# A change to a kernel

A Trainium2 kernel in Tile for eight cores. Each change is traced through the code before it is run; then its result is given, and at the end why.

## The inputs

From the reference program:

~~~python
D_MODEL = 2048
BATCH = 1
SEQ = 512
DEPTH = 1
CHUNK = 64
PLE_DIM = 256
DN_HEADS = 16
DN_HEAD_DIM = 128
DN_WIDTH = DN_HEADS * DN_HEAD_DIM
SHORT_CONV = 4
CONV_CH = D_MODEL
CONV_KERNEL = 31
N_BRANCHES = 2
EPS = 1e-6
IN_SIZES = (3 * DN_WIDTH,
            DN_WIDTH,
            DN_HEADS,
            DN_HEADS,
            2 * CONV_CH,
            CONV_CH,
            N_BRANCHES * D_MODEL)
IN_COLS = sum(IN_SIZES)
kernel_name = "hybrid_gdn_conformer_streaming_block"
_drawn_inputs = setup_float32
def setup_float32(seed: int = 0) -> dict:
    key = jax.random.key(0)
    ks = jax.random.split(key, 24)
    f32 = jnp.float32
    nrm = lambda k, shape, s: jax.random.normal(k, shape, f32) * s
    gain = lambda k, shape: 1.0 + 0.05 * jax.random.normal(k, shape, f32)
    dt = jnp.exp(jax.random.uniform(ks[7], (DEPTH, DN_HEADS), f32, np.log(1e-3), np.log(1e-1)))
    return {
        "x": nrm(ks[0], (BATCH, SEQ, D_MODEL), 1.0),
        "p": nrm(ks[1], (DEPTH, BATCH, SEQ, PLE_DIM), 1.0),
        "g_pre": gain(ks[2], (DEPTH, D_MODEL)),
        "w_in": nrm(ks[3], (DEPTH, D_MODEL, IN_COLS), D_MODEL ** -0.5),
        "b_gate": nrm(ks[4], (DEPTH, N_BRANCHES * D_MODEL), 0.02),
        "w_conv_qkv": nrm(ks[5], (DEPTH, SHORT_CONV, 3 * DN_WIDTH), SHORT_CONV ** -0.5),
        "a_log": jnp.log(jax.random.uniform(ks[6], (DEPTH, DN_HEADS), f32, 1.0, 16.0)),
        "dt_bias": dt + jnp.log(-jnp.expm1(-dt)),
        "g_dn_out": gain(ks[8], (DEPTH, DN_HEAD_DIM)),
        "w_dw": nrm(ks[9], (DEPTH, CONV_KERNEL, CONV_CH), CONV_KERNEL ** -0.5),
        "b_dw": nrm(ks[10], (DEPTH, CONV_CH), 0.02),
        "ln_g": gain(ks[11], (DEPTH, CONV_CH)),
        "ln_b": nrm(ks[12], (DEPTH, CONV_CH), 0.02),
        "w_br_a": nrm(ks[13], (DEPTH, DN_WIDTH, D_MODEL), DN_WIDTH ** -0.5),
        "w_br_b": nrm(ks[14], (DEPTH, CONV_CH, D_MODEL), CONV_CH ** -0.5),
        "w_out": nrm(ks[15], (DEPTH, D_MODEL, D_MODEL), D_MODEL ** -0.5),
        "g_post": gain(ks[16], (DEPTH, D_MODEL)),
        "w_ple_gate": nrm(ks[17], (DEPTH, D_MODEL, D_MODEL), D_MODEL ** -0.5),
        "w_ple_proj": nrm(ks[18], (DEPTH, PLE_DIM, D_MODEL), PLE_DIM ** -0.5),
        "g_ple": gain(ks[19], (DEPTH, D_MODEL)),
    }
def setup_float32(seed=0):
    import zlib
    import numpy as np
    out = dict(_drawn_inputs(seed))
    spreads = {}
    factors = {'b_gate': 8.0, 'b_dw': 4.292, 'ln_g': 3.024, 'ln_b': 8.0}
    for name, (base, spread) in spreads.items():
        noise = np.random.default_rng([zlib.crc32(name.encode()), seed]).standard_normal(out[name].shape)
        drawn = base * np.exp(spread * noise) if base else spread * noise
        out[name] = __import__('jax').numpy.asarray(drawn.astype(out[name].dtype))
    for name, factor in factors.items():
        out[name] = (out[name] * factor).astype(out[name].dtype)
    return out
def setup_inputs():
    return {k: jnp.asarray(v).astype(jnp.bfloat16) for k, v in setup_float32(0).items()}
~~~

## The kernel

This version passes the check below.

~~~python
import numpy as np
import ml_dtypes
from concourse import mybir, bass
import concourse.tile as tile
BF = mybir.dt.bfloat16
F32 = mybir.dt.float32
I32 = mybir.dt.int32
ACTF = mybir.ActivationFunctionType
ALU = mybir.AluOpType
G8 = [list(range(8))]
D = 2048
S = 512
KT = 16
EPS = 1e-6
ALL = ("core_a", "core_b", "hbm")
SEG = dict(q=0, k=2048, v=4096, za=6144, b=8192, a=8208, g1=8224, g2=10272, zb=12320, ga=14368, gb=16416)
def input_shard_spec():
    return {
        "a_log": (None, ALL),
        "dt_bias": (None, ALL),
        "w_dw": (None, None, ALL),
        "b_dw": (None, ALL),
        "ln_g": (None, ALL),
        "ln_b": (None, ALL),
        "w_br_a": (None, None, ALL),
        "w_br_b": (None, None, ALL),
        "w_out": (None, None, ALL),
        "g_post": (None, ALL),
        "w_ple_gate": (None, None, ALL),
        "w_ple_proj": (None, None, ALL),
        "g_ple": (None, ALL),
    }
def _consts():
    i = np.arange(128)
    eye = np.eye(128)
    U = (i[:, None] <= i[None, :]).astype(np.float64)
    Mneg = np.where(i[None, :] < i[:, None], -30000.0, 0.0)
    cols = [eye, U, Mneg]
    for l in range(7):
        B = 1 << l
        first = np.array([c for c in range(128) if (c // B) % 2 == 0])
        m = np.zeros((128, 64))
        for n, c in enumerate(first):
            blk = c // (2 * B)
            rows = np.arange(blk * 2 * B + B, blk * 2 * B + 2 * B)
            m[rows, n] = -1.0
        cols.append(m)
    m = np.zeros((128, 64))
    for n, c in enumerate(range(1, 128, 2)):
        m[c - 1, n] = -1.0
    cols.append(m)
    return np.concatenate(cols, axis=1).astype(ml_dtypes.bfloat16)
def kernel(tc, ins, outs):
    nc = tc.nc
    out = outs[0]
    V, A, PE, PL, SP = nc.vector, nc.scalar, nc.tensor, nc.gpsimd, nc.sync
    ctab = nc.inline_tensor(_consts(), name="ctab")
    NCON = 128 * 3 + 64 * 8
    from contextlib import ExitStack
    es = ExitStack()
    with es:
        P = es.enter_context(tc.sbuf_pool(name="main", bufs=1))
        WP = es.enter_context(tc.sbuf_pool(name="wp", bufs=6))
        dl_cm = tc.sbuf_pool(name="dl", bufs=1)
        DL = dl_cm.__enter__()
        TP = es.enter_context(tc.sbuf_pool(name="tmp", bufs=2, side="right"))
        early_cm = tc.sbuf_pool(name="early", bufs=1, side="right")
        E = early_cm.__enter__()
        PA = es.enter_context(tc.psum_pool(name="pacc", bufs=2))
        PD = es.enter_context(tc.psum_pool(name="pd", bufs=6))
        def acc(name="acc"):
            return PA.tile([128, 512], F32, name=name, tag="acc")
        def pd(shape, dt=F32, name="pd"):
            return PD.tile(shape, dt, name=name, tag="pd")
        pid = nc.sync.partition_id()
        w_in = ins["w_in"]
        vr16 = P.tile([16, 128], BF, name="vr16")
        vr = P.tile([64, 256], BF, name="vr")
        V.memset(vr[:], 0.0)
        con = P.tile([128, NCON], BF, name="con")
        al = P.tile([128, 2], BF, name="al")
        dtb = P.tile([128, 2], BF, name="dtb")
        gple = P.tile([128, 256], BF, name="gple")
        gpo = P.tile([128, 256], BF, name="gpo")
        wab = P.tile([128, KT, 4], BF, name="wab")
        xt = [E.tile([128, D], BF, name=f"x{c}", tag=f"x{c}") for c in range(4)]
        def loadx(c):
            SP.dma_start(out=xt[c][:], in_=ins["x"][0, c * 128:(c + 1) * 128, :])
        def loadw(name):
            t = WP.tile([128, KT, 256], BF, name=f"w_{name}", tag="w")
            SP.dma_start(out=t[:], in_=w_in[0, :, bass.ds(pid * 256 + SEG[name], 256)].rearrange("(k p) c -> p k c", p=128))
            return t
        loadx(0)
        SP.dma_start(out=vr16[:], in_=ins["g_pre"].rearrange("o (k p) -> (o k) p", p=128))
        A.dma_start(out=con[:, 0:128], in_=ctab[:, 0:128])
        loadx(1)
        loadx(2)
        loadx(3)
        PL.dma_start(out=al[:], in_=ins["a_log"][0:1, :].to_broadcast([128, 2]))
        PL.dma_start(out=dtb[:], in_=ins["dt_bias"][0:1, :].to_broadcast([128, 2]))
        W = {}
        W["g2"] = WP.tile([128, KT, 256], BF, name="w_g2", tag="w")
        for z in range(2):
            SP.dma_start(out=W["g2"][:, 8 * z:8 * z + 8, :], in_=w_in[0, z * 1024:(z + 1) * 1024, bass.ds(pid * 256 + SEG["g2"], 256)].rearrange("(k p) c -> p k c", p=128))
        for n in range(3):
            SP.dma_start(out=vr[4 * n:4 * n + 4, :], in_=ins["w_conv_qkv"][0, :, bass.ds(pid * 256 + 2048 * n, 256)])
        SP.dma_start(out=vr[12:14, :], in_=ins["b_gate"].rearrange("o (g c) -> (o g) c", g=2)[:, bass.ds(pid * 256, 256)])
        W["g1"] = loadw("g1")
        with nc.allow_non_contiguous_dma(reason="two columns per core"):
            SP.dma_start(out=wab[:, :, 0:2], in_=w_in[0, :, bass.ds(pid * 2 + SEG["b"], 2)].rearrange("(k p) c -> p k c", p=128))
            SP.dma_start(out=wab[:, :, 2:4], in_=w_in[0, :, bass.ds(pid * 2 + SEG["a"], 2)].rearrange("(k p) c -> p k c", p=128))
        PL.dma_start(out=vr[17:18, 0:128], in_=ins["g_dn_out"][:, :])
        PL.dma_start(out=vr[18:49, :], in_=ins["w_dw"][0, :, :])
        PL.dma_start(out=vr[14:15, :], in_=ins["b_dw"][:, :])
        PL.dma_start(out=vr[15:16, :], in_=ins["ln_g"][:, :])
        PL.dma_start(out=vr[16:17, :], in_=ins["ln_b"][:, :])
        PL.dma_start(out=gpo[:], in_=ins["g_post"][0:1, :].to_broadcast([128, 256]))
        PL.dma_start(out=gple[:], in_=ins["g_ple"][0:1, :].to_broadcast([128, 256]))
        PL.dma_start(out=con[:, 128:], in_=ctab[:, 128:])
        for nm in ("q", "k", "v"):
            W[nm] = loadw(nm)
        I_ = con[:, 0:128]
        U_ = con[:, 128:256]
        MN = con[:, 256:384]
        mneg = [con[:, 384 + 64 * l:384 + 64 * (l + 1)] for l in range(7)]
        mU0 = con[:, 384 + 448:384 + 512]
        st_own = P.tile([128, 8], F32, name="st_own")
        ub_own = P.tile([128, 2, S], BF, name="ub_own")
        oa_own = [P.tile([128, 2, 128], BF, name=f"oao{c}") for c in range(4)]
        mx_own = [P.tile([128, 2, 128], BF, name=f"mxo{c}") for c in range(4)]
        x1_own = [P.tile([128, 2, 128], BF, name=f"x1n{c}") for c in range(4)]
        s2_own = [P.tile([128, 1], F32, name=f"s2o{c}") for c in range(4)]
        s3_own = [P.tile([128, 1], F32, name=f"s3o{c}") for c in range(4)]
        fo_own = [P.tile([128, 256], BF, name=f"foo{c}") for c in range(4)]
        cc = {}
        def open_cc(tiles):
            cm = tc.collective(replica_groups=G8, shared_outs=[t[:] for t in tiles], sems=len(tiles))
            x = cm.__enter__()
            cc["cm"], cc["x"] = cm, x
            cc["sem"] = {id(t): x.sems[n] for n, t in enumerate(tiles)}
        def close_cc():
            cc["cm"].__exit__(None, None, None)
        def gather(dst, src):
            d, s = dst[:], src[:]
            if len(s.shape) == 3:
                d = d.rearrange("p r a b -> p r (a b)")
                s = s.rearrange("p a b -> p (a b)")
            ccx, sem = cc["x"], cc["sem"][id(dst)]
            d2 = d
            if len(d.shape) == 2:
                d2 = d.rearrange("p (r f) -> p r f", r=8)
            inc = ccx.remote_dma_broadcast_einops(d2, s, remote_sem=sem, repeat="R p f -> S p R f")
            ccx.wait_inc(sem, inc, acquire=[dst[:]])
        ones = P.tile([128, 1], BF, name="ones")
        V.memset(ones[:], 1.0)
        A.preload_act_table_set("natural_log_exp_and_others")
        gv = P.tile([128, 16], F32, name="gv")
        cv = P.tile([128, 2, 64], F32, name="cv")
        wz = E.tile([128, 512], BF, name="wz")
        V.memset(wz[:], 0.0)
        pw = acc("warm")
        def warm(n):
            for _ in range(n):
                w_ = PE.matmul(pw[:], lhsT=wz[:, 0:128], rhs=wz[:], start=True, stop=True)
            return w_
        warm(8)
        ssx = P.tile([128, 4, 2], F32, name="ssx")
        rx = P.tile([128, 4], F32, name="rx")
        hT = P.tile([128, KT, S], BF, name="hT")
        epsc = P.tile([128, 1], F32, name="epsc")
        V.memset(epsc[:], EPS)
        HX = 1344
        def after(i, j):
            tc.add_manual_dep(i.ins, j.ins.name, mybir.DependencyInfo(mybir.DependencyClass.NoSync, mybir.DependencyReason.DATA), reason="engine order")
        dgs = {}
        so = {"pe": [], "v": [], "a": []}
        xs_ = {}
        def xstat(c):
            junk = E.tile([128, D], BF, name="junk", tag="junk", bufs=1)
            sq_ = A.activation(out=junk[:, 0:HX], in_=xt[c][:, 0:HX], func=ACTF.Square, accum_out=ssx[:, c, 0:1])
            st_ = V.scalar_tensor_tensor(out=junk[:, HX:], in0=xt[c][:, HX:], scalar=1.0, in1=xt[c][:, HX:], op0=ALU.mult, op1=ALU.mult, accum_out=ssx[:, c, 1:2])
            ad_ = V.tensor_tensor(out=ssx[:, c, 0:1], in0=ssx[:, c, 0:1], in1=ssx[:, c, 1:2], op=ALU.add)
            lnv = TP.tile([128, 1], F32, name="lnv")
            ln_ = A.activation(out=lnv[:], in_=ssx[:, c, 0:1], func=ACTF.Ln, scale=1.0 / D, bias=epsc[:])
            ex_ = A.activation(out=rx[:, c:c + 1], in_=lnv[:], func=ACTF.Exp, scale=-0.5)
            dg = TP.tile([128, 128], BF, name="dg")
            dg_ = V.tensor_scalar(out=dg[:], in0=I_, scalar1=rx[:, c:c + 1], scalar2=None, op0=ALU.mult)
            dgs[c] = dg
            xs_[c] = dict(sq=sq_, st=st_, ad=ad_, ln=ln_, ex=ex_, dg=dg_, T=[], pe=[], cp=[])
        def xtrans(c):
            cs = slice(c * 128, (c + 1) * 128)
            for g in range(4):
                ps = pd([128, 4, 128])
                for k in range(4):
                    kt = g * 4 + k
                    xs_[c]["pe"].append(PE.matmul(ps[:, k, :], lhsT=xt[c][:, kt * 128:(kt + 1) * 128], rhs=dgs[c][:], start=True, stop=True))
                if g != 3:
                    xs_[c]["T"].append(V.tensor_tensor(out=hT[:, g * 4:g * 4 + 4, cs], in0=ps[:], in1=gv[:, g * 4:g * 4 + 4].unsqueeze(2).to_broadcast([128, 4, 128]), op=ALU.mult))
                else:
                    for k in range(4):
                        kt = g * 4 + k
                        xs_[c]["cp"].append(A.activation(out=hT[:, kt, cs], in_=ps[:, k, :], func=ACTF.Copy, scale=gv[:, kt:kt + 1]))
            return xs_[c]["T"][-1]
        psg2 = {}
        def ghalf(nm, hf, z):
            if z == 0:
                psg2[nm, hf] = acc() if nm == "g2" else pd([128, 512])
            zs_ = slice(z * 256, z * 256 + 256)
            for kt in range(KT):
                so["pe"].append(PE.matmul(psg2[nm, hf][:, zs_], lhsT=W[nm][:, kt, hf * 128:(hf + 1) * 128], rhs=hT[:, kt, zs_], start=(kt == 0), stop=(kt == KT - 1)))
        xstat(0)
        pt = pd([128, 16], BF)
        so["pe"].append(PE.transpose(pt[:], vr16[:], con[0:16, 0:16]))
        so["pe"].append(warm(4))
        gv_ = V.tensor_copy(out=gv[:], in_=pt[:])
        xstat(1)
        xtrans(0)
        so["pe"] += xs_[0]["pe"]
        so["pe"].append(warm(3))
        xstat(2)
        xtrans(1)
        so["pe"] += xs_[1]["pe"]
        so["pe"].append(warm(8))
        xstat(3)
        xtrans(2)
        so["pe"] += xs_[2]["pe"]
        ghalf("g2", 0, 0)
        ht_i = xtrans(3)
        so["pe"] += xs_[3]["pe"]
        ghalf("g2", 1, 0)
        ghalf("g1", 0, 0)
        ghalf("g2", 0, 1)
        NSO = len(so["pe"])
        x_ = xs_
        so["v"] = [x_[0]["st"], x_[0]["ad"], gv_, x_[0]["dg"]]
        for c in range(1, 4):
            so["v"] += [x_[c]["st"], x_[c]["ad"], x_[c - 1]["T"][0], x_[c]["dg"], x_[c - 1]["T"][1], x_[c - 1]["T"][2]]
        so["v"] += x_[3]["T"]
        so["a"] = [x_[0]["sq"], x_[0]["ln"], x_[0]["ex"]]
        for c in range(1, 4):
            so["a"] += [x_[c]["sq"], x_[c]["ln"], x_[c]["ex"]] + x_[c - 1]["cp"]
        so["a"] += x_[3]["cp"]
        for eng in so:
            for p_, n_ in zip(so[eng][:-1], so[eng][1:]):
                after(n_, p_)
        ld0 = A.preload_act_table_set("exp_and_others")
        after(ld0, x_[3]["ex"])
        ths = []
        def gth(hf):
            th = E.tile([128, S], BF, name=f"th{hf}")
            th_ = A.activation(out=th[:], in_=psg2["g2", hf][:], func=ACTF.Tanh, scale=0.5)
            after(th_, ld0)
            ths.append(th)
            return th_
        gth(0)
        for hf in range(2):
            pt = pd([128, 64], BF)
            PE.transpose(pt[:], vr[:, hf * 128:(hf + 1) * 128], con[0:64, 0:64])
            after(V.tensor_copy(out=cv[:, hf, :], in_=pt[:]), ht_i)
        hbg = P.tile([128, 2, 2], F32, name="hbg")
        V.tensor_scalar(out=hbg[:], in0=cv[:, :, 12:14], scalar1=0.5, scalar2=None, op0=ALU.mult)
        hdw = P.tile([128, 2, 32], F32, name="hdw")
        V.tensor_scalar(out=hdw[:, :, 0:31], in0=cv[:, :, 18:49], scalar1=0.5, scalar2=None, op0=ALU.mult)
        V.tensor_copy(out=hdw[:, :, 31:32], in_=cv[:, :, 14:15])
        ghalf("g1", 0, 1)
        ghalf("g2", 1, 1)
        for p_, n_ in zip(so["pe"][NSO - 1:-1], so["pe"][NSO:]):
            after(n_, p_)
        th_ = gth(1)
        ld = A.preload_act_table_set("natural_log_exp_and_others")
        after(ld, th_)
        mml = []
        def proj(w, hf, halves=False):
            ps = acc()
            for z in ((0, 256), (256, 512)) if halves else ((0, 512),):
                mml.clear()
                for kt in range(KT):
                    mml.append(PE.matmul(ps[:, z[0]:z[1]], lhsT=w[:, kt, hf * 128:(hf + 1) * 128], rhs=hT[:, kt, z[0]:z[1]], start=(kt == 0), stop=(kt == KT - 1)))
            return ps
        cdiag = [E.tile([128, 12, 128], BF, name=f"cdiag{n}", tag=f"x{n}") for n in range(2)]
        for hf in range(2):
            for s_ in (1, 0, 2):
                for tp in range(4):
                    col = cv[:, hf, 4 * s_ + tp:4 * s_ + tp + 1]
                    PL.tensor_scalar(out=cdiag[hf][:, s_ * 4 + tp, :], in0=I_, scalar1=col, scalar2=None, op0=ALU.mult)
        KC = 31
        upad = DL.tile([128, 2, S + 32], BF, name="upad")
        PL.memset(upad[:, :, 0:32], 0.0)
        uc = DL.tile([128, 2, S], F32, name="uc")
        ucb = DL.tile([128, 2, S], BF, name="ucb")
        def glu(hf):
            ps1 = psg2["g1", 0] if hf == 0 else proj(W["g1"], hf)
            return V.scalar_tensor_tensor(out=upad[:, hf, 32:], in0=ths[hf][:], scalar=1.0, in1=ps1[:], op0=ALU.add, op1=ALU.mult)
        glu(0)
        psab = pd([128, 4, 4])
        for c in range(4):
            for kt in range(KT):
                PE.matmul(psab[:, c, :], lhsT=hT[:, kt, c * 128:(c + 1) * 128], rhs=wab[:, kt, :], start=(kt == 0), stop=(kt == KT - 1))
        ab = P.tile([128, 4, 4], F32, name="ab")
        V.tensor_copy(out=ab[:], in_=psab[:])
        alf = P.tile([128, 2], F32, name="alf")
        after(A.activation(out=alf[:], in_=al[:], func=ACTF.Exp), ld)
        dtf = P.tile([128, 2], F32, name="dtf")
        after(V.tensor_copy(out=dtf[:], in_=dtb[:]), ht_i)
        beta = P.tile([128, 8], F32, name="beta")
        gb_ = P.tile([128, 8], BF, name="gb_")
        eb = P.tile([128, 8], F32, name="eb")
        ya_ = P.tile([128, 8], F32, name="ya_")
        for h in range(2):
            after(A.activation(out=eb[:, 4 * h:4 * h + 4], in_=ab[:, :, h], func=ACTF.Exp, scale=-1.0), ld)
            V.tensor_scalar(out=ya_[:, 4 * h:4 * h + 4], in0=ab[:, :, 2 + h], scalar1=dtf[:, h:h + 1], scalar2=None, op0=ALU.add)
        V.tensor_scalar(out=eb[:], in0=eb[:], scalar1=1.0, scalar2=None, op0=ALU.add)
        V.reciprocal(out=beta[:], in_=eb[:])
        na = P.tile([128, 8], F32, name="na")
        V.scalar_tensor_tensor(out=na[:], in0=ya_[:], scalar=-1.0, in1=ya_[:], op0=ALU.mult, op1=ALU.min)
        sp = P.tile([128, 8], F32, name="sp")
        after(A.activation(out=sp[:], in_=na[:], func=ACTF.Exp), ld)
        A.activation(out=sp[:], in_=sp[:], func=ACTF.Ln, bias=1.0)
        V.scalar_tensor_tensor(out=sp[:], in0=ya_[:], scalar=0.0, in1=sp[:], op0=ALU.max, op1=ALU.add)
        aneg = V.tensor_scalar(out=alf[:], in0=alf[:], scalar1=-1.0, scalar2=None, op0=ALU.mult)
        after(aneg, ht_i)
        for h in range(2):
            V.tensor_scalar(out=gb_[:, 4 * h:4 * h + 4], in0=sp[:, 4 * h:4 * h + 4], scalar1=alf[:, h:h + 1], scalar2=None, op0=ALU.mult)
        onesb = ones[:, 0:1].to_broadcast([128, 128])
        psg = pd([128, 16])
        PE.matmul(psg[:, 0:8], lhsT=U_, rhs=gb_[:], start=True, stop=True)
        PE.matmul(psg[:, 8:16], lhsT=onesb, rhs=gb_[:], start=True, stop=True)
        gc = P.tile([128, 16], F32, name="gc")
        V.tensor_copy(out=gc[:], in_=psg[:])
        ngc = P.tile([128, 8], F32, name="ngc")
        V.tensor_scalar(out=ngc[:], in0=gc[:, 0:8], scalar1=-1.0, scalar2=None, op0=ALU.mult)
        glm = P.tile([128, 8], F32, name="glm")
        V.tensor_tensor(out=glm[:], in0=gc[:, 8:16], in1=gc[:, 0:8], op=ALU.subtract)
        eg = P.tile([128, 8], F32, name="eg")
        after(A.activation(out=eg[:], in_=gc[:, 0:8], func=ACTF.Exp), ld)
        egl = P.tile([128, 8], F32, name="egl")
        after(A.activation(out=egl[:], in_=gc[:, 8:16], func=ACTF.Exp), ld)
        eke = P.tile([128, 8], F32, name="eke")
        after(A.activation(out=eke[:], in_=glm[:], func=ACTF.Exp), ld)
        DT = DL.tile([128, 8, 128], BF, name="DT")
        bDT = DL.tile([128, 8, 128], BF, name="bDT")
        Eg = DL.tile([128, 2, S], BF, name="Eg")
        last_exp = None
        for h in range(2):
            ps1 = pd([128, 4, 128])
            for c in range(4):
                gbc = gb_[:, 4 * h + c:4 * h + c + 1].to_broadcast([128, 128])
                PE.matmul(ps1[:, c, :], lhsT=gbc, rhs=U_, start=True, stop=True)
            after(A.activation(out=Eg[:, h, :], in_=ps1[:].rearrange("p c t -> p (c t)"), func=ACTF.Exp), ld)
            ps2 = pd([128, 4, 128])
            for c in range(4):
                gbc = gb_[:, 4 * h + c:4 * h + c + 1].to_broadcast([128, 128])
                PE.matmul(ps2[:, c, :], lhsT=gbc, rhs=U_, start=True, stop=False)
                PE.matmul(ps2[:, c, :], lhsT=I_, rhs=MN, start=False, stop=True)
            for c in range(4):
                m = 4 * h + c
                last_exp = A.activation(out=DT[:, m, :], in_=ps2[:, c, :], func=ACTF.Exp, bias=ngc[:, m:m + 1])
                after(last_exp, ld)
                V.tensor_scalar(out=bDT[:, m, :], in0=DT[:, m, :], scalar1=beta[:, m:m + 1], scalar2=None, op0=ALU.mult)
        def rsqrt(out_, x, n, tag, E_=None):
            e = E_ or V
            y = TP.tile([128, n], F32, name="rs_y", tag=f"rsy{tag}")
            t = TP.tile([128, n], F32, name="rs_t", tag=f"rst{tag}")
            V.tensor_scalar(out=t[:].bitcast(I32), in0=x.bitcast(I32), scalar1=1, scalar2=None, op0=ALU.logical_shift_right)
            V.tensor_scalar(out=y[:].bitcast(I32), in0=t[:].bitcast(I32), scalar1=-1.0, scalar2=float(0x5f3759df), op0=ALU.mult, op1=ALU.add)
            for it in range(2):
                dst = out_ if it == 1 else y[:]
                if e is V:
                    V.scalar_tensor_tensor(out=t[:], in0=y[:], scalar=-0.5, in1=y[:], op0=ALU.mult, op1=ALU.mult)
                    V.tensor_tensor(out=t[:], in0=t[:], in1=x, op=ALU.mult)
                    last = V.scalar_tensor_tensor(out=dst, in0=t[:], scalar=1.5, in1=y[:], op0=ALU.add, op1=ALU.mult)
                else:
                    e.tensor_tensor(out=t[:], in0=y[:], in1=y[:], op=ALU.mult)
                    e.tensor_tensor(out=t[:], in0=t[:], in1=x, op=ALU.mult)
                    e.tensor_scalar(out=t[:], in0=t[:], scalar1=-0.5, scalar2=1.5, op0=ALU.mult, op1=ALU.add)
                    last = e.tensor_tensor(out=dst, in0=t[:], in1=y[:], op=ALU.mult)
            return last
        glu(1)
        ssn = P.tile([128, 16], F32, name="ssn")
        rn = P.tile([128, 16], F32, name="rn")
        rnb = P.tile([128, 16], BF, name="rnb")
        hd = [dict() for _ in range(2)]
        qkvT = {}
        Xs, Ys, Ns, QKs = [], [], [], []
        for h in range(2):
            X = DL.tile([128, 4, 128], BF, name=f"X{h}")
            Y = DL.tile([128, 4, 128], BF, name=f"Y{h}")
            for c in range(4):
                PL.tensor_copy(out=X[:, c, :], in_=I_)
                PL.tensor_copy(out=Y[:, c, :], in_=I_)
            Xs.append(X)
            Ys.append(Y)
        def qkvproj(s, nm, hf):
            ps = proj(W[nm], hf)
            pad = E.tile([128, S + 4], BF, name="pad", tag="pad", bufs=3)
            PL.memset(pad[:, 0:4], 0.0)
            A.activation(out=pad[:, 4:], in_=ps[:], func=ACTF.Copy)
            pc = pd([128, S])
            for tp in range(4):
                PE.matmul(pc[:], lhsT=cdiag[hf][:, s * 4 + tp, :], rhs=pad[:, 1 + tp:1 + tp + S], start=(tp == 0), stop=(tp == 3))
            t = DL.tile([128, S], BF, name=f"{nm}T{hf}", tag=f"r{nm}{hf}")
            after(A.activation(out=t[:], in_=pc[:], func=ACTF.Silu), last_exp)
            qkvT[nm, hf] = t
        psbs = []
        def front(h):
            pss = pd([128, 8])
            for qi, nm in enumerate(("q", "k")):
                sq = DL.tile([128, S], BF, name="sq", tag="sq", bufs=2)
                A.activation(out=sq[:], in_=qkvT[nm, h][:], func=ACTF.Square)
                for c in range(4):
                    PE.matmul(pss[:, qi * 4 + c:qi * 4 + c + 1], lhsT=sq[:, c * 128:(c + 1) * 128], rhs=ones[:], start=True, stop=True)
            sn_i = V.tensor_scalar(out=ssn[:, 8 * h:8 * h + 8], in0=pss[:], scalar1=EPS, scalar2=None, op0=ALU.add)
            rsqrt(rn[:, 8 * h:8 * h + 8], ssn[:, 8 * h:8 * h + 8], 8, f"n{h}", PL)
            PL.tensor_scalar(out=rnb[:, 8 * h:8 * h + 4], in0=rn[:, 8 * h:8 * h + 4], scalar1=128.0 ** -0.5, scalar2=None, op0=ALU.mult)
            rn_i = PL.tensor_copy(out=rnb[:, 8 * h + 4:8 * h + 8], in_=rn[:, 8 * h + 4:8 * h + 8])
            for qi, nm in ((1, "k"), (0, "q")):
                psb = pd([128, 4, 128])
                for c in range(4):
                    j = 8 * h + 4 * qi + c
                    bm_ = PE.matmul(psb[:, c, :], lhsT=rnb[:, j:j + 1].to_broadcast([128, 128]), rhs=I_, start=True, stop=True)
                    if qi == 1 and c == 0:
                        psbs.append(bm_)
                t = DL.tile([128, S], BF, name=f"{nm}n{h}")
                V.tensor_tensor(out=t[:], in0=qkvT[nm, h][:], in1=psb[:].rearrange("p c t -> p (c t)"), op=ALU.mult)
                hd[h][nm] = t
            kn, qn = hd[h]["k"], hd[h]["q"]
            psG = pd([128, 4, 128])
            for c in range(4):
                cs = slice(c * 128, (c + 1) * 128)
                PE.matmul(psG[:, c, :], lhsT=kn[:, cs], rhs=kn[:, cs], start=True, stop=True)
            N = DL.tile([128, 4, 128], BF, name=f"N{h}")
            V.tensor_tensor(out=N[:], in0=bDT[:, 4 * h:4 * h + 4, :], in1=psG[:], op=ALU.mult)
            Ns.append(N)
            return sn_i, rn_i
        def qkmat(h):
            kn, qn = hd[h]["k"], hd[h]["q"]
            psQ = pd([128, 4, 128])
            for c in range(4):
                cs = slice(c * 128, (c + 1) * 128)
                PE.matmul(psQ[:, c, :], lhsT=kn[:, cs], rhs=qn[:, cs], start=True, stop=True)
            QK = DL.tile([128, 4, 128], BF, name=f"QK{h}", tag=f"rq{h}")
            V.tensor_tensor(out=QK[:], in0=DT[:, 4 * h:4 * h + 4, :], in1=psQ[:], op=ALU.mult)
            qd = DL.tile([128, S], BF, name=f"qd{h}", tag=f"rk{h}")
            V.tensor_tensor(out=qd[:], in0=qn[:], in1=Eg[:, h, :], op=ALU.mult)
            hd[h]["qd"] = qd
            QKs.append(QK)
        pins = []
        for h in range(2):
            qkvproj(1, "k", h)
            qkvproj(0, "q", h)
            if h == 1:
                mq = list(mml)
            pins.append(front(h))
        for h in range(2):
            qkvproj(2, "v", h)
        after(psbs[1], mml[12])
        after(psbs[0], mq[12])
        early_cm.__exit__(None, None, None)
        g1_cm = tc.sbuf_pool(name="g1", bufs=1, side="right", reuse_waits="tile")
        GP = g1_cm.__enter__()
        st_all = GP.tile([128, 8, 8], F32, name="st_all")
        ub_all = GP.tile([128, 8, 2, S], BF, name="ub_all")
        oa_all = [GP.tile([128, 8, 2, 128], BF, name=f"oaa{c}") for c in range(4)]
        open_cc([st_all, ub_all] + oa_all)
        W["zb"] = loadw("zb")
        W["za"] = loadw("za")
        W["ga"] = loadw("ga")
        W["gb"] = loadw("gb")
        def loadw2(name):
            t = WP.tile([128, KT, 256], BF, name=f"w_{name}", tag="w")
            SP.dma_start(out=t[:], in_=ins[name][0].rearrange("(k p) c -> p k c", p=128))
            return t
        wbra = loadw2("w_br_a")
        wbrb = loadw2("w_br_b")
        wout = loadw2("w_out")
        wpg = loadw2("w_ple_gate")
        wpp = P.tile([128, 2, 256], BF, name="wpp")
        SP.dma_start(out=wpp[:], in_=ins["w_ple_proj"][0].rearrange("(k p) c -> p k c", p=128))
        pT_in = DL.tile([128, 4, 256], BF, name="pin")
        SP.dma_start(out=pT_in[:], in_=ins["p"][0, 0].rearrange("(c p) f -> p c f", p=128))
        xown = P.tile([128, 4, 256], BF, name="xown")
        SP.dma_start(out=xown[:], in_=ins["x"][0, :, bass.ds(pid * 256, 256)].rearrange("(c p) f -> p c f", p=128))
        def half(t, l, which):
            B = 1 << l
            return t[:].rearrange("p m (n two b) -> p two (m n) b", two=2, b=B)[:, which]
        def halfm(t, m, l, which):
            B = 1 << l
            return t[:, m, :].rearrange("p (n two b) -> p two n b", two=2, b=B)[:, which]
        def pview(ps, l):
            B = 1 << l
            return ps[:].rearrange("p m (n b) -> p (m n) b", b=B)
        for h in range(2):
            N, X, Y = Ns[h], Xs[h], Ys[h]
            psL = pd([128, 4, 64])
            for m in range(4):
                PE.matmul(psL[:, m, :], lhsT=N[:, m, :], rhs=con[:, 0:128:2], start=True, stop=True)
            z0 = DL.tile([128, 4, 64], BF, name="z0", tag="z0", bufs=2)
            V.tensor_tensor(out=z0[:], in0=psL[:], in1=mneg[0].unsqueeze(1).to_broadcast([128, 4, 64]), op=ALU.mult)
            Ye = Y[:, :, 0::2]
            V.tensor_tensor(out=Ye, in0=Ye, in1=z0[:], op=ALU.add)
            x0 = DL.tile([128, 4, 64], BF, name="x0t", tag="z0", bufs=2)
            V.tensor_tensor(out=x0[:], in0=N[:, :, 1::2], in1=mU0.unsqueeze(1).to_broadcast([128, 4, 64]), op=ALU.mult)
            Xo = X[:, :, 1::2]
            V.tensor_tensor(out=Xo, in0=Xo, in1=x0[:], op=ALU.add)
        def level(l):
            B = 1 << l
            nb = 64 // B
            Zl, pz = [], []
            for h in range(2):
                Z = DL.tile([128, 4, 128], BF, name="Z", tag="Z", bufs=4)
                PL.memset(Z[:], 0.0)
                Zl.append(Z)
                psZ = pd([128, 4, 64])
                for m in range(4):
                    PE.matmul(psZ[:, m, :], lhsT=Ns[h][:, m, :], rhs=halfm(Ys[h], m, l, 0), start=True, stop=True)
                pz.append(psZ)
            for h in range(2):
                Z, psZ = Zl[h], pz[h]
                V.tensor_tensor(
                    out=half(Z, l, 0) if l == 6 else Z[:].rearrange("p m (n two b) -> p two m n b", two=2, b=B)[:, 0],
                    in0=psZ[:] if l == 6 else psZ[:].rearrange("p m (n b) -> p m n b", b=B),
                    in1=mneg[l].unsqueeze(1).to_broadcast([128, 4, 64]) if l == 6 else mneg[l].rearrange("p (n b) -> p n b", b=B).unsqueeze(1).to_broadcast([128, 4, nb, B]),
                    op=ALU.mult)
            for h in range(2):
                X, Y, Z = Xs[h], Ys[h], Zl[h]
                if l < 6:
                    psY = pd([128, 4, 64])
                    for m in range(4):
                        PE.matmul(psY[:, m, :], lhsT=I_, rhs=halfm(Y, m, l, 0), start=True, stop=False)
                        PE.matmul(psY[:, m, :], lhsT=X[:, m, :], rhs=halfm(Z, m, l, 0), start=False, stop=True)
                    A.activation(out=half(Y, l, 0), in_=pview(psY, l), func=ACTF.Copy)
                psX = pd([128, 4, 64])
                for m in range(4):
                    PE.matmul(psX[:, m, :], lhsT=Z[:, m, :], rhs=halfm(X, m, l, 1), start=True, stop=True)
                V.tensor_tensor(out=half(X, l, 1), in0=half(X, l, 1), in1=pview(psX, l), op=ALU.add)
        def tok(h):
            kn, vT = hd[h]["k"], qkvT["v", h]
            psk = pd([128, 4, 128], BF)
            psv = pd([128, 4, 128], BF)
            for c in range(4):
                cs = slice(c * 128, (c + 1) * 128)
                PE.transpose(psk[:, c, :], kn[:, cs], I_)
                PE.transpose(psv[:, c, :], vT[:, cs], I_)
            vk = DL.tile([128, 4, 256], BF, name=f"vk{h}")
            Ke = DL.tile([128, 4, 128], BF, name=f"Ke{h}")
            V.tensor_tensor(out=vk[:, :, 0:128], in0=eg[:, 4 * h:4 * h + 4].unsqueeze(2).to_broadcast([128, 4, 128]), in1=psk[:], op=ALU.mult)
            for c in range(3):
                A.activation(out=Ke[:, c, :], in_=psk[:, c, :], func=ACTF.Copy, scale=eke[:, 4 * h + c:4 * h + c + 1])
            A.activation(out=vk[:, :, 128:256], in_=psv[:], func=ACTF.Copy)
            hd[h]["vk"], hd[h]["Ke"] = vk, Ke
        level(1)
        qkmat(0)
        level(2)
        qkmat(1)
        level(3)
        tok(0)
        level(4)
        tok(1)
        level(5)
        level(6)
        zbs = []
        for hf in range(2):
            ps = proj(W["zb"], hf)
            zb = DL.tile([128, S], BF, name=f"zb{hf}")
            A.activation(out=zb[:], in_=ps[:], func=ACTF.Silu)
            zbs.append(zb)
        for h in range(2):
            X, vk = Xs[h], hd[h]["vk"]
            WU = DL.tile([128, 4, 256], BF, name=f"WU{h}")
            for g in range(2):
                ps = pd([128, 2, 256])
                for m in range(2):
                    PE.matmul(ps[:, m, :], lhsT=X[:, 2 * g + m, :], rhs=vk[:, 2 * g + m, :], start=True, stop=True)
                for m in range(2):
                    c = 2 * g + m
                    if g == 0:
                        A.activation(out=WU[:, c, :], in_=ps[:, m, :], func=ACTF.Copy, scale=beta[:, 4 * h + c:4 * h + c + 1])
                    else:
                        V.tensor_scalar(out=WU[:, c, :], in0=ps[:, m, :], scalar1=beta[:, 4 * h + c:4 * h + c + 1], scalar2=None, op0=ALU.mult)
            hd[h]["WU"] = WU
        Ss = [[None] * 4 for _ in range(2)]
        for h in range(2):
            WU, Ke, QK, qd = hd[h]["WU"], hd[h]["Ke"], QKs[h], hd[h]["qd"]
            psq = pd([128, 3, 128])
            for c in range(3):
                PE.matmul(psq[:, c, :], lhsT=Ke[:, c, :], rhs=WU[:, c, 128:256], start=True, stop=True)
            Qs = DL.tile([128, 3, 128], BF, name=f"Qs{h}")
            A.activation(out=Qs[:], in_=psq[:], func=ACTF.Copy)
            psp = pd([128, 2, 128])
            for c in (1, 2):
                PE.matmul(psp[:, c - 1, :], lhsT=WU[:, c, 0:128], rhs=Ke[:, c, :], start=True, stop=True)
            PT = DL.tile([128, 2, 128], BF, name=f"PT{h}")
            for c in (1, 2):
                V.scalar_tensor_tensor(out=PT[:, c - 1, :], in0=I_, scalar=egl[:, 4 * h + c:4 * h + c + 1], in1=psp[:, c - 1, :], op0=ALU.mult, op1=ALU.subtract)
            psr = pd([128, 3, 128])
            for c in (1, 2, 3):
                PE.matmul(psr[:, c - 1, :], lhsT=WU[:, c, 0:128], rhs=QK[:, c, :], start=True, stop=True)
            RT = DL.tile([128, 3, 128], BF, name=f"RT{h}")
            V.tensor_tensor(out=RT[:], in0=qd[:, 128:512].rearrange("p (c t) -> p c t", c=3), in1=psr[:], op=ALU.subtract)
            Ss[h][1] = Qs[:, 0, :]
            hd[h]["RT"], hd[h]["PT"], hd[h]["Qs"] = RT, PT, Qs
        for c in (1, 2):
            for h in range(2):
                PT, Qs = hd[h]["PT"], hd[h]["Qs"]
                pS = pd([128, 128])
                PE.matmul(pS[:], lhsT=PT[:, c - 1, :], rhs=Ss[h][c], start=True, stop=True)
                sn = DL.tile([128, 128], BF, name=f"S{h}_{c}")
                V.tensor_tensor(out=sn[:], in0=Qs[:, c, :], in1=pS[:], op=ALU.add)
                Ss[h][c + 1] = sn[:]
        convs = []
        for hf in range(2):
            convs.append(V.tensor_scalar(out=uc[:, hf, :], in0=upad[:, hf, 2:2 + S], scalar1=hdw[:, hf, 0:1], scalar2=hdw[:, hf, 31:32], op0=ALU.mult, op1=ALU.add))
            for tp in range(1, KC):
                dst = ucb if tp == KC - 1 else uc
                convs.append(V.scalar_tensor_tensor(out=dst[:, hf, :], in0=upad[:, hf, 2 + tp:2 + tp + S], scalar=hdw[:, hf, tp:tp + 1], in1=uc[:, hf, :], op0=ALU.mult, op1=ALU.add))
        pst = pd([128, 8])
        squ = DL.tile([128, 2, S], BF, name="squ", tag="a1")
        for hf in range(2):
            squ_i = A.activation(out=squ[:, hf, :], in_=ucb[:, hf, :], func=ACTF.Square)
        for j, src in ((0, ucb), (1, squ)):
            for c in range(4):
                for hf in range(2):
                    pst_i = PE.matmul(pst[:, j * 4 + c:j * 4 + c + 1], lhsT=src[:, hf, c * 128:(c + 1) * 128], rhs=ones[:], start=(hf == 0), stop=(hf == 1))
        V.tensor_copy(out=st_own[:], in_=pst[:])
        gather(st_all, st_own)
        stt = P.tile([128, 8], F32, name="stt")
        PL.tensor_tensor(out=st_all[:, 0:4, :], in0=st_all[:, 0:4, :], in1=st_all[:, 4:8, :], op=ALU.add)
        PL.tensor_tensor(out=st_all[:, 0:2, :], in0=st_all[:, 0:2, :], in1=st_all[:, 2:4, :], op=ALU.add)
        PL.tensor_tensor(out=stt[:], in0=st_all[:, 0, :], in1=st_all[:, 1, :], op=ALU.add)
        PL.tensor_scalar(out=stt[:], in0=stt[:], scalar1=1.0 / D, scalar2=None, op0=ALU.mult)
        var = P.tile([128, 4], F32, name="var")
        PL.tensor_tensor(out=var[:], in0=stt[:, 0:4], in1=stt[:, 0:4], op=ALU.mult)
        PL.tensor_tensor(out=var[:], in0=stt[:, 4:8], in1=var[:], op=ALU.subtract)
        PL.tensor_scalar(out=var[:], in0=var[:], scalar1=0.0, scalar2=EPS, op0=ALU.max, op1=ALU.add)
        lnr = P.tile([128, 8], F32, name="lnr")
        rsqrt(lnr[:, 0:4], var[:], 4, "ln", PL)
        PL.tensor_scalar(out=stt[:, 0:4], in0=stt[:, 0:4], scalar1=-1.0, scalar2=None, op0=ALU.mult)
        PL.tensor_tensor(out=lnr[:, 4:8], in0=stt[:, 0:4], in1=lnr[:, 0:4], op=ALU.mult)
        lnh = P.tile([128, 2, 8], BF, name="lnh")
        PL.tensor_copy(out=lnh[:, 0, :], in_=lnr[:])
        ln_i = PL.tensor_tensor(out=lnh[:, 1, :], in0=lnr[:], in1=lnh[:, 0, :], op=ALU.subtract)
        pTT = DL.tile([128, 2, S], BF, name="pTT")
        for k in range(2):
            ps = pd([128, 4, 128], BF)
            for c in range(4):
                PE.transpose(ps[:, c, :], pT_in[:, c, k * 128:(k + 1) * 128], I_)
            A.activation(out=pTT[:, k, :], in_=ps[:].rearrange("p c t -> p (c t)"), func=ACTF.Copy)
        zs = []
        for h in range(2):
            ps = proj(W["za"], h)
            zt = P.tile([128, S], BF, name=f"zs{h}")
            A.activation(out=zt[:], in_=ps[:], func=ACTF.Silu)
            zs.append(zt)
        eh = P.tile([128, 4, 256], BF, name="eh")
        for g in range(2):
            ps = pd([128, 2, 256])
            for m in range(2):
                c = 2 * g + m
                for k in range(2):
                    PE.matmul(ps[:, m, :], lhsT=pTT[:, k, c * 128:(c + 1) * 128], rhs=wpp[:, k, :], start=(k == 0), stop=(k == 1))
            A.activation(out=eh[:, 2 * g:2 * g + 2, :], in_=ps[:], func=ACTF.Copy)
        pss = pd([128, 8])
        t1s = []
        for c in range(4):
            cs = slice(c * 128, (c + 1) * 128)
            pso = pd([128, 2, 128])
            for h in range(2):
                WU, QK = hd[h]["WU"], QKs[h]
                PE.matmul(pso[:, h, :], lhsT=WU[:, c, 128:256], rhs=QK[:, c, :], start=True, stop=(c == 0))
                if c > 0:
                    PE.matmul(pso[:, h, :], lhsT=Ss[h][c], rhs=hd[h]["RT"][:, c - 1, :], start=False, stop=True)
            sqo = DL.tile([128, 2, 128], BF, name="sqo", tag="sqo", bufs=2)
            A.activation(out=sqo[:], in_=pso[:], func=ACTF.Square)
            t1 = DL.tile([128, 2, 128], BF, name=f"t1_{c}")
            for h in range(2):
                PE.matmul(pss[:, 2 * c + h:2 * c + h + 1], lhsT=sqo[:, h, :], rhs=ones[:], start=True, stop=True)
                V.scalar_tensor_tensor(out=t1[:, h, :], in0=pso[:, h, :], scalar=cv[:, 0, 17:18], in1=zs[h][:, cs], op0=ALU.mult, op1=ALU.mult)
            t1s.append(t1)
        ms = TP.tile([128, 8], F32, name="ms", tag="ms")
        V.tensor_scalar(out=ms[:], in0=pss[:], scalar1=1.0 / 128, scalar2=EPS, op0=ALU.mult, op1=ALU.add)
        rob = TP.tile([128, 8], BF, name="rob", tag="rob")
        rsqrt(rob[:], ms[:], 8, "o")
        for c in range(4):
            psb = pd([128, 2, 128])
            for h in range(2):
                PE.matmul(psb[:, h, :], lhsT=rob[:, 2 * c + h:2 * c + h + 1].to_broadcast([128, 128]), rhs=I_, start=True, stop=True)
            oa_i = V.tensor_tensor(out=oa_own[c][:], in0=t1s[c][:], in1=psb[:], op=ALU.mult)
            after(oa_i, ln_i)
            gather(oa_all[c], oa_own[c])
        psA = pd([128, 4, 128])
        psB = pd([128, 4, 128])
        for o, pp in ((0, psA), (4, psB)):
            for c in range(4):
                for z in range(2):
                    psB_i = PE.matmul(pp[:, c, :], lhsT=lnh[:, z, o + c:o + c + 1].to_broadcast([128, 128]), rhs=I_, start=(z == 0), stop=(z == 1))
        for hf in range(2):
            zb = zbs[hf]
            a1 = DL.tile([128, S], F32, name="a1", tag="a1", bufs=1)
            V.tensor_tensor(out=a1[:], in0=ucb[:, hf, :], in1=psA[:].rearrange("p c t -> p (c t)"), op=ALU.mult)
            V.tensor_tensor(out=a1[:], in0=a1[:], in1=psB[:].rearrange("p c t -> p (c t)"), op=ALU.add)
            a2 = DL.tile([128, S], BF, name="a2", tag="a2", bufs=2)
            a2_i = A.activation(out=a2[:], in_=a1[:], func=ACTF.Silu, scale=cv[:, hf, 15:16], bias=cv[:, hf, 16:17])
            V.tensor_tensor(out=ub_own[:, hf, :], in0=a2[:], in1=zb[:], op=ALU.mult)
        gather(ub_all, ub_own)
        tg = {}
        gprev = []
        for gi, nm in ((0, "ga"), (1, "gb")):
            for hf in range(2):
                ps = proj(W[nm], hf)
                if nm == "gb" and hf == 1:
                    after(mml[2], psB_i)
                if nm == "ga" and hf == 1:
                    after(mml[12], pst_i)
                if gprev:
                    after(mml[0], gprev[-1])
                gprev.append(mml[-1])
                t = P.tile([128, S], BF, name=f"t{nm}{hf}")
                gi_last = A.activation(out=t[:], in_=ps[:], func=ACTF.Tanh, scale=0.5, bias=hbg[:, hf, gi:gi + 1])
                if nm == "ga" and hf == 1:
                    after(gi_last, squ_i)
                if nm == "gb" and hf == 1:
                    after(gi_last, a2_i)
                tg[gi, hf] = t
        ld6 = A.preload_act_table_set("natural_log_exp_and_others")
        after(ld6, gi_last)
        after(ld6, a2_i)
        m1 = P.tile([128, 4, 2, 128], BF, name="m1")
        for c in range(4):
            cs = slice(c * 128, (c + 1) * 128)
            psa = pd([128, 2, 128])
            for hf in range(2):
                for kt in range(KT):
                    bra_i = PE.matmul(psa[:, hf, :], lhsT=wbra[:, kt, hf * 128:(hf + 1) * 128], rhs=oa_all[c][:, kt // 2, kt % 2, :], start=(kt == 0), stop=(kt == KT - 1))
                    if c == 0 and hf == 0 and kt == 0:
                        after(bra_i, gprev[-1])
            for hf in range(2):
                V.scalar_tensor_tensor(out=m1[:, c, hf, :], in0=tg[0, hf][:, cs], scalar=1.0, in1=psa[:, hf, :], op0=ALU.add, op1=ALU.mult)
        close_cc()
        dl_cm.__exit__(None, None, None)
        LP = es.enter_context(tc.sbuf_pool(name="late", bufs=1, reuse_waits="tile"))
        mx_all = [LP.tile([128, 8, 2, 128], BF, name=f"mxa{c}") for c in range(4)]
        x1_all = [LP.tile([128, 8, 2, 128], BF, name=f"x1a{c}") for c in range(4)]
        s2_all = [LP.tile([128, 8, 1], F32, name=f"s2a{c}") for c in range(4)]
        s3_all = [LP.tile([128, 8, 1], F32, name=f"s3a{c}") for c in range(4)]
        fo_all = [LP.tile([128, 8, 256], BF, name=f"foa{c}") for c in range(4)]
        open_cc(mx_all + x1_all + s2_all + s3_all + fo_all)
        for c in range(4):
            cs = slice(c * 128, (c + 1) * 128)
            psb = pd([128, 2, 128])
            for hf in range(2):
                for kt in range(KT):
                    PE.matmul(psb[:, hf, :], lhsT=wbrb[:, kt, hf * 128:(hf + 1) * 128], rhs=ub_all[:, kt // 2, kt % 2, cs], start=(kt == 0), stop=(kt == KT - 1))
            m2 = LP.tile([128, 2, 128], F32, name="m2", tag="m2", bufs=2)
            for hf in range(2):
                V.scalar_tensor_tensor(out=m2[:, hf, :], in0=tg[1, hf][:, cs], scalar=1.0, in1=psb[:, hf, :], op0=ALU.add, op1=ALU.mult)
                V.tensor_tensor(out=mx_own[c][:, hf, :], in0=m2[:, hf, :], in1=m1[:, c, hf, :], op=ALU.add)
            gather(mx_all[c], mx_own[c])
        r2 = P.tile([128, 4], F32, name="r2")
        r3 = P.tile([128, 4], F32, name="r3")
        order = {"pe": [], "v": [], "a": []}
        def seq(eng, first, last=None):
            order[eng].append((first, last if last is not None else first))
        wps, mgT, x1o, x1b, pgs, sgs, oms = {}, {}, {}, {}, {}, {}, {}
        def gemm(dst, src, w, c, k0, k1):
            for kt in range(k0, k1):
                i_ = PE.matmul(dst[:], lhsT=src[c][:, kt // 2, kt % 2, :], rhs=w[:, kt, :], start=(kt == 0), stop=(kt == KT - 1))
                if kt == k0:
                    f_ = i_
            seq("pe", f_, i_)
        def WO(c, k0, k1):
            if k0 == 0:
                wps[c] = pd([128, 256])
            gemm(wps[c], mx_all, wout, c, k0, k1)
            if k1 < KT:
                return
            jk = LP.tile([128, 256], BF, name="jk", tag="jk", bufs=2)
            seq("a", A.activation(out=jk[:], in_=wps[c][:], func=ACTF.Square, scale=0.5, accum_out=s2_own[c][:]))
            gather(s2_all[c], s2_own[c])
            mgT[c] = LP.tile([128, 256], BF, name=f"mgT{c}")
            seq("v", V.scalar_tensor_tensor(out=mgT[c][:], in0=wps[c][:], scalar=0.5, in1=gpo[:], op0=ALU.mult, op1=ALU.mult))
        def rs(dst, src, tag):
            t = TP.tile([128, 1], F32, name="fr", tag=f"fr{tag}")
            seq("v", V.tensor_reduce(out=t[:], in_=src[:].rearrange("p r s -> p s r"), axis=mybir.AxisListType.X, op=ALU.add))
            a_ = A.activation(out=t[:], in_=t[:], func=ACTF.Ln, scale=1.0 / D, bias=epsc[:])
            seq("a", a_, A.activation(out=dst, in_=t[:], func=ACTF.Exp, scale=-0.5))
        def R2(c):
            rs(r2[:, c:c + 1], s2_all[c], "r2")
            x1b[c] = LP.tile([128, 256], BF, name="x1b", tag="x1b", bufs=2)
            seq("v", V.scalar_tensor_tensor(out=x1b[c][:], in0=mgT[c][:], scalar=r2[:, c:c + 1], in1=xown[:, c, :], op0=ALU.mult, op1=ALU.add))
            x1o[c] = LP.tile([128, 256], F32, name=f"x1o{c}")
            seq("v", V.scalar_tensor_tensor(out=x1o[c][:], in0=mgT[c][:], scalar=r2[:, c:c + 1], in1=xown[:, c, :], op0=ALU.mult, op1=ALU.add))
        def X1(c):
            pm = pd([128, 2, 128], BF)
            for hf in range(2):
                i_ = PE.transpose(pm[:, hf, :], x1b[c][:, hf * 128:(hf + 1) * 128], I_)
                if hf == 0:
                    f_ = i_
            seq("pe", f_, i_)
            seq("a", A.activation(out=x1_own[c][:], in_=pm[:], func=ACTF.Copy))
            gather(x1_all[c], x1_own[c])
        def PMM(c, k0, k1):
            if k0 == 0:
                pgs[c] = pd([128, 256])
            gemm(pgs[c], x1_all, wpg, c, k0, k1)
        def SG1(c):
            om = LP.tile([128, 256], F32, name="om", tag="om", bufs=2)
            oms[c] = om
            f_ = A.activation(out=om[:], in_=pgs[c][:], func=ACTF.Exp, scale=-1.0)
            A.activation(out=om[:], in_=om[:], func=ACTF.Ln, bias=1.0)
            seq("a", f_, A.activation(out=om[:], in_=om[:], func=ACTF.Exp, scale=-1.0))
        def SE(c):
            seq("v", V.tensor_tensor(out=oms[c][:], in0=oms[c][:], in1=eh[:, c, :], op=ALU.mult))
        def SQ3(c):
            jk = LP.tile([128, 256], BF, name="jk", tag="jk", bufs=2)
            seq("a", A.activation(out=jk[:], in_=oms[c][:], func=ACTF.Square, accum_out=s3_own[c][:]))
            gather(s3_all[c], s3_own[c])
        def GP(c):
            sgs[c] = LP.tile([128, 256], F32, name=f"sg{c}")
            seq("v", V.tensor_tensor(out=sgs[c][:], in0=oms[c][:], in1=gple[:], op=ALU.mult))
        def R3(c):
            rs(r3[:, c:c + 1], s3_all[c], "r3")
        def FO(c):
            seq("v", V.scalar_tensor_tensor(out=fo_own[c][:], in0=sgs[c][:], scalar=r3[:, c:c + 1], in1=x1o[c][:], op0=ALU.mult, op1=ALU.add))
        def FOG(c):
            gather(fo_all[c], fo_own[c])
            SP.dma_start(out=out[0, c * 128:(c + 1) * 128, :], in_=fo_all[c][:].rearrange("p r f -> p (r f)"))
        KS = 6
        WO(0, 0, KT)
        R2(0)
        WO(1, 0, KT)
        WO(2, 0, KS)
        X1(0)
        R2(1)
        WO(2, KS, KT)
        WO(3, 0, KS)
        X1(1)
        R2(2)
        WO(3, KS, KT)
        PMM(0, 0, KS)
        X1(2)
        R2(3)
        PMM(0, KS, KT)
        SG1(0)
        PMM(1, 0, KS)
        X1(3)
        SE(0)
        SQ3(0)
        GP(0)
        PMM(1, KS, KT)
        for c in range(1, 4):
            SG1(c)
            R3(c - 1)
            SE(c)
            SQ3(c)
            FO(c - 1)
            FOG(c - 1)
            GP(c)
            if c < 3:
                PMM(c + 1, 0, KT)
        R3(3)
        FO(3)
        FOG(3)
        for eng in order:
            o = order[eng]
            for (f0, l0), (f1, l1) in zip(o[:-1], o[1:]):
                after(f1, l0)
        close_cc()
        g1_cm.__exit__(None, None, None)
~~~

## The check

Each version is built for the chip and then run in the instruction-level simulator with its race detector on. The run must end, and the outputs must be finite and agree with the reference within bounds. A version can fail by a data race, a semaphore race, a deadlock, NaN or inf, wrong values, a read of memory that it has not written, or a refusal by the build. The simulator fills memory that was never written with NaN and refuses most reads of bytes that still belong to an earlier tile. Tile gives a tile its slot at its first write; tiles of one tag take their slots in the order in which the code first writes them, while other ready work may be reordered; a deadlock over slots is found when the kernel is built.

## Change 1, to the kernel above

~~~diff
--- before.py
+++ after.py
@@ -2,6 +2,7 @@
 import ml_dtypes
 from concourse import mybir, bass
 import concourse.tile as tile
+from concourse.libnrt import PhysicalAddress, get_dma_mask_from_physical, logical_to_physical_core_id
 BF = mybir.dt.bfloat16
 F32 = mybir.dt.float32
 I32 = mybir.dt.int32
@@ -821,8 +822,18 @@
             rs(r3[:, c:c + 1], s3_all[c], "r3")
         def FO(c):
             seq("v", V.scalar_tensor_tensor(out=fo_own[c][:], in0=sgs[c][:], scalar=r3[:, c:c + 1], in1=x1o[c][:], op0=ALU.mult, op1=ALU.add))
+        def to_rank0(dst, src):
+            ccx, sem = cc["x"], cc["sem"][id(dst)]
+            for arm in tc.SwitchCoreId([mybir.EngineType.Pool], n=128):
+                me = arm.logical % 8
+                phys = [logical_to_physical_core_id(arm.logical - me + r, 0, trn_type="TRN2") for r in range(8)]
+                masks = [get_dma_mask_from_physical(p_, phys[0]) for p_ in phys]
+                pa = PhysicalAddress.from_phys(phys[0])
+                ccx.remote_dma_fused([bass.RemoteDMATransfer(dma_engine_mask=masks[me], srcs=[src[:]], dsts=[bass.Dst(dst[:, me, :], rid=pa.rid, pnc=pa.pnc, write_sem=sem.sem)])])
+                if me == 0:
+                    ccx.wait_inc(sem, sum(bin(m_).count("1") for m_ in masks), acquire=[dst[:]])
         def FOG(c):
-            gather(fo_all[c], fo_own[c])
+            to_rank0(fo_all[c], fo_own[c])
             SP.dma_start(out=out[0, c * 128:(c + 1) * 128, :], in_=fo_all[c][:].rearrange("p r f -> p (r f)"))
         KS = 6
         WO(0, 0, KT)
~~~

### Trace

1. Hunks in order.
   - The import adds `PhysicalAddress`, `get_dma_mask_from_physical` and `logical_to_physical_core_id`, which touch no memory.
   - The new `to_rank0(dst, src)` opens `tc.SwitchCoreId([mybir.EngineType.Pool], n=128)`. It computes `me`, eight physical ids and eight masks, sends `src` to `dst[:, me, :]` at `phys[0]`, and waits only under `if me == 0`. It uses the collective's semaphore for `fo_all[c]`.
   - `FOG(c)` replaces `gather(fo_all[c], fo_own[c])` with `to_rank0(fo_all[c], fo_own[c])`. The following `SP.dma_start` to `out` is unchanged.
   - No tile, tag, PSUM bank or pool is added.

2. Shapes of the new send. `fo_own[c]` is `[128, 256]` BF and `fo_all[c]` is `[128, 8, 256]` BF. `dst[:, me, :]` is `[128, 256]`, so source and destination agree in shape and dtype. For `me = 0` the range along the free dimension is elements 0 to 255, for `me = 3` it is 768 to 1023, and for `me = 7` it is 1792 to 2047. The eight senders fill all 2048 columns of rank 0 without overlap. Both ends are SBUF, so no operand is illegal for a DMA.

3. Names. `cc["x"]` and `cc["sem"]` are looked up at call time. The last `open_cc` before `FOG` is `open_cc(mx_all + x1_all + s2_all + s3_all + fo_all)`, with `sems=len(tiles)` equal to 20, so `id(fo_all[c])` is a key for c = 0 to 3. The function `GP` defined later shadows the pool of that name, but `to_rank0` uses neither. This lookup closes.

4. Target selection. With logical id 5, `me = 5` and `arm.logical - me = 0`, so `phys` covers logical cores 0 to 7 and `phys[0]` is logical 0. With logical id 13, `me = 5` and the base is 8, within its own group of eight. `pa` is built from `phys[0]` in every arm, never from `phys[me]` or another rank. Every one of the eight sends therefore carries `rid=pa.rid, pnc=pa.pnc` of rank 0. No line sends to ranks 1 to 7.

5. Semaphore count on rank 0. Sender r uses `masks[r]`, and rank 0 waits for `sum(bin(m_).count("1") for m_ in masks)`, the popcounts of all eight. If each engine in a mask adds one increment on completion, the sum is exactly the total of the eight transfers, so no smaller set can meet it. The Trainium skill's page on DMA says that each participating engine's last descriptor is a strongly ordered increment landing after that engine's data, and that only the full count means everything has landed. How the fused remote call itself counts is not in the printed lines. Each `fo_all[c]` has its own semaphore, so c = 0 increments cannot satisfy the c = 1 wait.

6. Can rank 0's wait block the others? On rank 0, Pool waits in `FOG(0)` until all eight send chunk 0. Others send after `FO(0)`, which needs `R3(0)`, which needs `s3_all[0]`. That gather is issued in `SQ3(0)`, and even `SQ3(1)` precedes `FOG(0)` in the loop. For c = 3, `SQ3(3)` was issued before `FOG(2)`. Every core runs the same order, and each send depends only on gathers earlier in it. Ranks 1 to 7 do not wait for the arrival count in the switch. No cycle appears from these lines.

7. Source lifetime. `fo_own[c]` is four separate tiles `foo0` to `foo3` in the bufs=1 pool `main`, each written once by `FO(c)`. A slow send of chunk 0 is not overwritten by chunk 1, since it writes another tile.

8. Reads on rank 0. `SP.dma_start(out=out[0, c * 128:(c + 1) * 128, :], in_=fo_all[c][:]...)` reads all 2048 columns. The wait carries `acquire=[dst[:]]`, so the store is a reader after the acquire on rank 0. Rank 0's output for c = 0, a middle c = 2 and the last c = 3 holds all eight slices. This core is covered.

9. Reads on ranks 1 to 7. The store stands outside the switch and has no condition on the core, so it runs on every core. Who writes `fo_all[c]` on rank 5? Before the change, `gather` broadcast with `repeat="R p f -> S p R f"`, so each rank received eight slices and waited with `wait_inc(sem, inc, acquire=[dst[:]])`. After the change rank 5's `fo_all[c]` receives nothing: step 4 shows all sends going to rank 0, and rank 5's own slice also leaves for rank 0. No memset or local copy touches `fo_all`, and the removed gather was its only writer.

10. What bytes lie there? `fo_all` lives in `LP`, opened after `dl_cm.__exit__`, with `reuse_waits="tile"`, so it may take space that `dl` held. The bytes are either from an earlier tile or never written. The first case is a refused read, and in the second the bytes hold the NaN fill. The `acquire` is in another core's arm, and at run time it supplies no data on rank 5. First trip, `FOG(0)`: 128 rows by 2048 BF elements are read, none of them written for that tile. `FOG(3)` is the same.

11. Could the outcome be harmless? Rows of `out` on ranks 1 to 7 would matter little if only rank 0's output were compared. The lines that select which core's output is compared are left out. The read itself occurs on seven cores regardless, and the check names a read of unwritten memory as a failure.

12. Weighing. Target shapes, semaphore total, source lifetime and Pool order hold on the printed lines. The unconditional store on ranks 1 to 7 is met on every schedule and reads a tile with no writer there. The forecast is a read of memory that was never written or still belongs to another tile, with NaN in an output as the nearest alternative. The remaining room for a pass rests on a check that tolerates those reads and looks only at rank 0.

Verdict before the run: it reads memory that it has not written, or goes out of bounds (chance of passing: 27 in 100).

### Result

The version read memory that it had not written, or went out of bounds.

~~~text
concourse.bass_interp.WorkerFailure: Worker process crashed during simulation: 2 (exit code 1), 3 (exit code 1), 5 (exit code 1), 6 (exit code 1), 7 (exit code 1), 8 (exit code 1)
Worker 2 raised RuntimeError: Attempt to read data for sbuf tensor foa0_1993 (id: 232) accessed memory that's potentially conflicting with
- pin_1005 (line 480, id: 144)
- z0_1025 (line 498, id: 148)
- x0t_1028 (line 502, id: 149)
- Z_1275 (line 511, 
~~~

## Trying a fix

Steps 9 and 10 found this: workers 2, 3, 5, 6, 7 and 8 read `foa0_1993` (`fo_all[0]`) over `pin_1005`, `z0_1025`, `x0t_1028`, `Z_1275` from `dl`; the list is cut. The store must run only where data arrives: rank 0's arm, issued by Pool, the switched engine.

~~~diff
--- before.py
+++ after.py
@@ -823,5 +823,5 @@
         def FO(c):
             seq("v", V.scalar_tensor_tensor(out=fo_own[c][:], in0=sgs[c][:], scalar=r3[:, c:c + 1], in1=x1o[c][:], op0=ALU.mult, op1=ALU.add))
-        def to_rank0(dst, src):
+        def to_rank0(dst, src, c):
             ccx, sem = cc["x"], cc["sem"][id(dst)]
             for arm in tc.SwitchCoreId([mybir.EngineType.Pool], n=128):
@@ -833,7 +833,7 @@
                 if me == 0:
                     ccx.wait_inc(sem, sum(bin(m_).count("1") for m_ in masks), acquire=[dst[:]])
+                    PL.dma_start(out=out[0, c * 128:(c + 1) * 128, :], in_=dst[:].rearrange("p r f -> p (r f)"))
         def FOG(c):
-            to_rank0(fo_all[c], fo_own[c])
-            SP.dma_start(out=out[0, c * 128:(c + 1) * 128, :], in_=fo_all[c][:].rearrange("p r f -> p (r f)"))
+            to_rank0(fo_all[c], fo_own[c], c)
         KS = 6
         WO(0, 0, KT)
~~~

Only rank 0 now reads `fo_all[c]`, and a dependent inside an arm waits for that arm's count. Pool on rank 0 stalls there, but the peers' sends need only gathers issued earlier, so no cycle appears. The risks are a check that also compares the outputs of ranks 1 to 7, which are now unwritten, the increment total of the fused send, and a DMA inside an arm. A pass is somewhat more likely than a failure. Chance of passing: 66 in 100.

The patched version passed the check.

The pass confirms that rank 0's arm gets its count and that the check accepts no store on ranks 1 to 7; the patched version was not run on a chip. The patch cures the fault. It gives up the store's issue from SP: rank 0's Pool likely waits there ahead of its later sends. The text before the patch says "workers 2, 3, 5, 6, 7 and 8 read `foa0_1993`"; the printed read error is Worker 2's, and the others are listed as crashed.

## Why change 1 failed

The deciding rule is the check's own: most reads of bytes that still belong to an earlier tile are refused, and this store's is one of them. Before the change, `gather` broadcast to all eight cores, so every core had its data when the unconditional store read `fo_all[c]`. The declared `wait_inc` could not replace that: after the join the count is padded on the other cores, which supplies no data.

A chip (not run) would copy stale bytes into the outputs of ranks 1 to 7, while rank 0 would get all eight slices if each engine in a mask adds one increment there too. By the code, no kernel line reads those other outputs.

The trace in hindsight. Steps 9 and 10 decided it, by the true cause.

Step 6 is false in "On rank 0, Pool waits in `FOG(0)`": by default `wait_inc` executes nothing and holds no engine. In the failing version the later accesses of `fo_all[c]` on rank 0, here the SP store, wait for the count. Its finding of no cycle still stands.

Step 5 rested on an unprinted rule, one increment per mask engine. The patched version keeps these lines and passes, so rank 0's count is met in the simulator. Its ranks 1 to 7 store nothing to `out`, and the check accepts that, so likely only rank 0's output is compared, the case that step 11 left open. The read itself is refused all the same, as step 11 said.

To carry over. When a broadcast to all cores is narrowed to one receiver, check every later read of the destination on the other cores: a store outside the core switch still reads a buffer that nothing fills there.
